# Start-up load order, a first down-projection operand split during the up phase, mixer pool reuse and the layer-norm shift on ScalarE in the two-layer trunk kernel

A Trainium2 kernel in Tile, reviewed for correctness before it was run.

## The reference

~~~python
import jax, jax.numpy as jnp
from jax import lax
import numpy as np
D_MODEL = 2048
BATCH = 1
SEQ = 256
DEPTH = 2
CHUNK = 64
A_HEAD_DIM = 128
A_WIDTH = D_MODEL // 2
A_HEADS = A_WIDTH // A_HEAD_DIM
A_LEFT_CHUNKS = 8
A_BAND = A_LEFT_CHUNKS + 1
A_MAX_REL = 256
B_WIDTH = D_MODEL - A_WIDTH
CONV_WIDTH = 3
C_BLOCK = 128
C_WIDTH = D_MODEL
C_GROUPS = 8
FFN_HIDDEN = -(-8 * D_MODEL // (3 * 256)) * 256
N_EVEN = (DEPTH + 1) // 2
N_ODD = DEPTH // 2
EPS = 1e-6
NEG_INF = -1e30
kernel_name = 'hybrid_chunk_attn_conv_gmlp_trunk'
def rms_norm(x, g):
    x32 = x.astype(jnp.float32)
    y = x32 * lax.rsqrt(jnp.mean(x32 * x32, axis=-1, keepdims=True) + EPS)
    return (y * g.astype(jnp.float32)).astype(x.dtype)
def layer_norm(x, g, b):
    x32 = x.astype(jnp.float32)
    mu = jnp.mean(x32, axis=-1, keepdims=True)
    xc = x32 - mu
    var = jnp.mean(xc * xc, axis=-1, keepdims=True)
    y = xc * lax.rsqrt(var + EPS) * g.astype(jnp.float32) + b.astype(jnp.float32)
    return y.astype(x.dtype)
def band_attention(q, k, v, rel_bias):
    bsz, seq, heads, dh = q.shape
    nc = seq // CHUNK
    qc = q.reshape(bsz, nc, CHUNK, heads, dh)
    pad = ((0, 0), (A_LEFT_CHUNKS * CHUNK, 0), (0, 0), (0, 0))
    kp = jnp.pad(k, pad).reshape(bsz, nc + A_LEFT_CHUNKS, CHUNK, heads, dh)
    vp = jnp.pad(v, pad).reshape(bsz, nc + A_LEFT_CHUNKS, CHUNK, heads, dh)
    band_idx = jnp.arange(nc)[:, None] + jnp.arange(A_BAND)[None, :]
    kb = kp[:, band_idx].reshape(bsz, nc, A_BAND * CHUNK, heads, dh)
    vb = vp[:, band_idx].reshape(bsz, nc, A_BAND * CHUNK, heads, dh)
    scores = jnp.einsum('bnqhd,bnkhd->bhnqk', qc, kb).astype(jnp.float32) * (dh ** -0.5)
    q_pos = jnp.arange(CHUNK)[:, None] + A_LEFT_CHUNKS * CHUNK
    k_pos = jnp.arange(A_BAND * CHUNK)[None, :]
    rel_idx = jnp.clip(q_pos - k_pos, -A_MAX_REL, A_MAX_REL) + A_MAX_REL
    bias = rel_bias.astype(jnp.float32)[:, rel_idx]
    scores = scores + bias[:, None]
    valid = jnp.repeat(band_idx >= A_LEFT_CHUNKS, CHUNK, axis=1)
    scores = jnp.where(valid[None, None, :, None, :], scores, NEG_INF)
    p = jax.nn.softmax(scores, axis=-1).astype(v.dtype)
    out = jnp.einsum('bhnqk,bnkhd->bnqhd', p, vb)
    return out.reshape(bsz, seq, heads * dh)
def gated_short_conv(b_gate, c_gate, h, conv_w):
    z = c_gate * h
    seq = z.shape[1]
    zp = jnp.pad(z, ((0, 0), (CONV_WIDTH - 1, 0), (0, 0)))
    y = conv_w[0] * zp[:, 0:seq]
    for j in range(1, CONV_WIDTH):
        y = y + conv_w[j] * zp[:, j:j + seq]
    return b_gate * y
def mixer_ab(h, w_in, rel_bias, conv_w, w_out):
    bsz, seq, _ = h.shape
    proj = h @ w_in
    cuts = [A_WIDTH, 2 * A_WIDTH, 3 * A_WIDTH, 3 * A_WIDTH + B_WIDTH, 3 * A_WIDTH + 2 * B_WIDTH]
    q, k, v, b_gate, c_gate, hv = jnp.split(proj, cuts, axis=-1)
    shp = (bsz, seq, A_HEADS, A_HEAD_DIM)
    attn = band_attention(q.reshape(shp), k.reshape(shp), v.reshape(shp), rel_bias)
    conv = gated_short_conv(b_gate, c_gate, hv, conv_w)
    return jnp.concatenate([attn, conv], axis=-1) @ w_out
def mixer_c(h, w_in, ln_g, ln_b, w_s, b_s, w_out):
    bsz, seq, _ = h.shape
    nb = seq // C_BLOCK
    z = jax.nn.gelu(h @ w_in, approximate=False)
    u, v = jnp.split(z, 2, axis=-1)
    v = layer_norm(v, ln_g, ln_b)
    pos = jnp.arange(C_BLOCK)
    mask = (pos[None, :] // CHUNK) <= (pos[:, None] // CHUNK)
    w_m = jnp.where(mask[None], w_s, jnp.zeros_like(w_s))
    vg = v.reshape(bsz, nb, C_BLOCK, C_GROUPS, C_WIDTH // C_GROUPS)
    s = jnp.einsum('gts,bnsgd->bntgd', w_m, vg) + jnp.transpose(b_s)[:, :, None]
    return (u * s.reshape(bsz, seq, C_WIDTH)) @ w_out
def swiglu(h, w_gate, w_up, w_down):
    return (jax.nn.silu(h @ w_gate) * (h @ w_up)) @ w_down
def setup_inputs(seed: int = 0) -> dict:
    key = jax.random.key(seed)
    ks = jax.random.split(key, 17)
    nrm = jax.random.normal
    f32 = jnp.float32
    in_ab = 3 * A_WIDTH + 3 * B_WIDTH
    return {
        'x': nrm(ks[0], (BATCH, SEQ, D_MODEL), f32),
        'mix_norm': 1.0 + 0.02 * nrm(ks[1], (DEPTH, D_MODEL), f32),
        'ab_w_in': nrm(ks[2], (N_EVEN, D_MODEL, in_ab), f32) * D_MODEL ** -0.5,
        'ab_rel_bias': 0.5 * nrm(ks[3], (N_EVEN, A_HEADS, 2 * A_MAX_REL + 1), f32),
        'ab_conv_w': nrm(ks[4], (N_EVEN, CONV_WIDTH, B_WIDTH), f32) * CONV_WIDTH ** -0.5,
        'ab_w_out': nrm(ks[5], (N_EVEN, A_WIDTH + B_WIDTH, D_MODEL), f32) * (A_WIDTH + B_WIDTH) ** -0.5,
        'c_w_in': nrm(ks[6], (N_ODD, D_MODEL, 2 * C_WIDTH), f32) * D_MODEL ** -0.5,
        'c_ln_g': 1.0 + 0.02 * nrm(ks[7], (N_ODD, C_WIDTH), f32),
        'c_ln_b': 0.02 * nrm(ks[8], (N_ODD, C_WIDTH), f32),
        'c_w_s': nrm(ks[9], (N_ODD, C_GROUPS, C_BLOCK, C_BLOCK), f32) * C_BLOCK ** -0.5,
        'c_b_s': 1.0 + 0.02 * nrm(ks[10], (N_ODD, C_GROUPS, C_BLOCK), f32),
        'c_w_out': nrm(ks[11], (N_ODD, C_WIDTH, D_MODEL), f32) * C_WIDTH ** -0.5,
        'ffn_norm': 1.0 + 0.02 * nrm(ks[12], (DEPTH, D_MODEL), f32),
        'ffn_w_gate': nrm(ks[13], (DEPTH, D_MODEL, FFN_HIDDEN), f32) * D_MODEL ** -0.5,
        'ffn_w_up': nrm(ks[14], (DEPTH, D_MODEL, FFN_HIDDEN), f32) * D_MODEL ** -0.5,
        'ffn_w_down': nrm(ks[15], (DEPTH, FFN_HIDDEN, D_MODEL), f32) * FFN_HIDDEN ** -0.5,
        'final_norm': 1.0 + 0.02 * nrm(ks[16], (D_MODEL,), f32),
    }
def reference(x, mix_norm, ab_w_in, ab_rel_bias, ab_conv_w, ab_w_out, c_w_in, c_ln_g, c_ln_b,
              c_w_s, c_b_s, c_w_out, ffn_norm, ffn_w_gate, ffn_w_up, ffn_w_down, final_norm):
    for layer in range(DEPTH):
        i = layer // 2
        h = rms_norm(x, mix_norm[layer])
        if layer % 2 == 0:
            x = x + mixer_ab(h, ab_w_in[i], ab_rel_bias[i], ab_conv_w[i], ab_w_out[i])
        else:
            x = x + mixer_c(h, c_w_in[i], c_ln_g[i], c_ln_b[i], c_w_s[i], c_b_s[i], c_w_out[i])
        h = rms_norm(x, ffn_norm[layer])
        x = x + swiglu(h, ffn_w_gate[layer], ffn_w_up[layer], ffn_w_down[layer])
    return rms_norm(x, final_norm)
_first_inputs = setup_inputs
def setup_inputs(seed=0):
    import zlib
    import numpy as np
    out = dict(_first_inputs(seed))
    spreads = {}
    factors = {'c_ln_g': 7.74, 'c_ln_b': 7.803, 'c_b_s': 6.871, 'ffn_norm': 3.279, 'final_norm': 2.903}
    for name, (base, spread) in spreads.items():
        noise = np.random.default_rng([zlib.crc32(name.encode()), seed]).standard_normal(out[name].shape)
        drawn = base * np.exp(spread * noise) if base else spread * noise
        out[name] = __import__('jax').numpy.asarray(drawn.astype(out[name].dtype))
    for name, factor in factors.items():
        out[name] = (out[name] * factor).astype(out[name].dtype)
    return out
_narrow_inputs = setup_inputs
def setup_inputs(seed=0):
    out = dict(_narrow_inputs(seed))
    wider = {'c_ln_g': 6.15, 'c_ln_b': 6.2, 'c_b_s': 6.16, 'final_norm': 3.27}
    for name, times in wider.items():
        mean = out[name].mean()
        out[name] = (mean + times * (out[name] - mean)).astype(out[name].dtype)
    return out
_drawn_inputs = setup_inputs
def setup_inputs(seed=0):
    import zlib
    import numpy as np
    out = dict(_drawn_inputs(seed))
    spreads = {}
    factors = {}
    for name, (base, spread) in spreads.items():
        noise = np.random.default_rng([zlib.crc32(name.encode()), seed]).standard_normal(out[name].shape)
        drawn = base * np.exp(spread * noise) if base else spread * noise
        out[name] = __import__('jax').numpy.asarray(drawn.astype(out[name].dtype))
    for name, factor in factors.items():
        out[name] = (out[name] * factor).astype(out[name].dtype)
    return out
~~~

## The kernel before

This version passed the check below.

~~~python
import heapq
from contextlib import ExitStack
import concourse.bass as bass
import concourse.tile as tile
from concourse import mybir
from concourse.masks import make_identity
from concourse._compat import with_exitstack
F32 = mybir.dt.float32
F32R = mybir.dt.float32r
AF = mybir.ActivationFunctionType
ALU = mybir.AluOpType
AX = mybir.AxisListType
PSUM = bass.MemoryType.PSUM
P = 128
S = 256
M = S // P
D = 2048
NB = 512
KD = D // P
CH = 64
HD = 128
NH = 8
AW = NH * HD
BW = D - AW
CONV = 3
FF = 5632
KF = FF // P
G = 8
GW = D // G
EPS = 1e-6
NEG = -1e30
CONST_PAD = 928
SMALL_PAD = 256
RIGHT_PAD = 992
RC = 4
RAW_BUFS = 3
W_BUFS = 2
LOAD_AHEAD = 4
PREP_AHEAD = 2
MIX = "NNSNSNSN"
WINDOWS = (
    "c0 c1 end_b gate s0 s1 : t2+2",
    "c0 c1 product s0 s1 : ha+1 la+1",
    "c0 c1 t1+2 s0 s1 : t2+2",
    "c0 c1 s0 s1 : ha+1 la+1",
    "c0 c1 t1+2 s0 s1 : t2+2",
    "c0 c1 s0 s1 : ha+1 la+1",
    "c0 c1 s0 s1 : first",
    "c0 c1 s0 s1 : end_a1 end_a2 t1+3",
)
S_FORMS, N_FORMS = 7, 6
A11, A12, A22, S1, S3, S2, S4 = range(S_FORMS)
NA21, NA11, NA12, NA22, NS3, NS5 = range(N_FORMS)
@with_exitstack
def trunk_kernel(
    ctx: ExitStack,
    tc: tile.TileContext,
    x, mix_norm, ab_w_in, ab_rel_bias, ab_conv_w, ab_w_out, c_w_in, c_ln_g, c_ln_b,
    c_w_s, c_b_s, c_w_out, ffn_norm, ffn_w_gate, ffn_w_up, ffn_w_down, final_norm, out,
):
    nc = tc.nc
    const = ctx.enter_context(tc.tile_pool(name="const", bufs=1))
    wpool = ctx.enter_context(tc.tile_pool(name="wpool", bufs=1))
    resid = ctx.enter_context(tc.tile_pool(name="resid", bufs=1))
    small = ctx.enter_context(tc.tile_pool(name="small", bufs=2))
    small.tile([P, SMALL_PAD // 4], F32, name="small_pad", bufs=1)
    right = ctx.enter_context(tc.tile_pool(name="right", bufs=1, side="right"))
    right.tile([P, RIGHT_PAD // 4], F32, name="right_pad")
    sides = {}
    def open_pool(name, side):
        es = ExitStack()
        pool = es.enter_context(tc.tile_pool(name=name, bufs=1, side=side, reuse_waits="tile"))
        sides[name] = es
        return pool
    def close_pool(*names):
        for name in names:
            sides.pop(name).close()
    xpool = [None]
    psum = ctx.enter_context(tc.tile_pool(name="psum", bufs=1, space=PSUM))
    def bank(i):
        return psum.tile([P, 512], F32, tag=f"b{i}", name=f"b{i}", bufs=1)
    turn = {"tp": 0, "ms": 0, "acc": 0}
    mixed = [False]
    def tp_bank():
        turn["tp"] += 1
        return bank(4 if mixed[0] else 4 + turn["tp"] % 2)
    def ms_bank():
        turn["ms"] += 1
        return bank(6 + turn["ms"] % 2)
    def acc_banks():
        turn["acc"] += 1
        return [bank(2 * (turn["acc"] % 2) + m) for m in range(M)]
    phases = []
    steps = []
    class Step:
        pass
    def add_step(kind, key, k0, first, last, src):
        st = Step()
        st.pi, st.kind, st.key, st.k0 = len(phases) - 1, kind, key, k0
        st.first, st.last, st.src = first, last, src
        steps.append(st)
    def phase(name, kt, blocks):
        phases.append(name)
        for w, c0, key in blocks:
            for k0 in range(0, kt, RC):
                add_step("std", key, k0, k0 == 0, k0 + RC == kt, [(w, c0)])
    def mixed_phase(name, kinds, blocks):
        phases.append(name)
        for left, right, key in blocks:
            for i, kind in enumerate(kinds):
                add_step(kind, key, 2 * i, i == 0, i == len(kinds) - 1, [left, right])
    w_in, w_out = ab_w_in[0], ab_w_out[0]
    ab_order = [0, 2, 4, 1, 3, 5, 8, 10, 6, 9, 11, 7]
    phase("ab_in", KD, [(w_in, c * NB, c) for c in ab_order])
    phase("ab_out", KD, [(w_out, c * NB, c) for c in range(D // NB)])
    def ffn_phases(i):
        mixed_phase(
            f"up{i}", MIX,
            [((ffn_w_gate[i], j * NB), (ffn_w_up[i], j * NB), j) for j in range(FF // NB)],
        )
        phase(f"down{i}", KF, [(ffn_w_down[i], c * NB, c) for c in range(D // NB)])
    ffn_phases(0)
    phase("c_in", KD, [(c_w_in[0], c * NB, c) for c in (4, 5, 6, 7, 0, 1, 2, 3)])
    phase("c_out", KD, [(c_w_out[0], c * NB, c) for c in range(D // NB)])
    ffn_phases(1)
    raws, parts, parts_a = {}, {}, {}
    mixw = [None]
    def load(t):
        if t >= len(steps) or t in raws:
            return
        s = steps[t]
        r = wpool.tile([P, RC, NB], F32, tag="raw", name="raw", bufs=RAW_BUFS)
        raws[t] = r
        def part(dst, w, c0, k, n):
            nc.sync.dma_start(
                dst, w[k * P : (k + n) * P, c0 : c0 + NB].rearrange("(k p) n -> p k n", p=P)
            )
        if s.kind != "std":
            for side, (w, c0) in enumerate(s.src):
                part(r[:, side::2, :], w, c0, s.k0, 2)
            return
        (w, c0), = s.src
        if t:
            part(r, w, c0, s.k0, RC)
        else:
            part(r[:, 0:2, :], w, c0, 0, 2)
            return lambda: part(r[:, 2:4, :], w, c0, 2, 2)
    def split(hi, lo, src):
        nc.scalar.copy(hi, src)
        nc.vector.tensor_tensor(out=lo, in0=src, in1=hi.bitcast(F32), op=ALU.subtract)
    def prep_a_hi(t):
        if t in parts_a:
            return
        hi = mixw[0].tile([P, 3, NB], F32R, tag="ha", name="ha")
        nc.scalar.copy(hi, raws[t][:, 1:4, :])
        parts_a[t] = (hi, None)
    def prep_a_lo(t):
        hi, lo = parts_a[t]
        if lo is None:
            lo = mixw[0].tile([P, 3, NB], F32R, tag="la", name="la")
            nc.vector.tensor_tensor(
                out=lo, in0=raws[t][:, 1:4, :], in1=hi.bitcast(F32), op=ALU.subtract
            )
            parts_a[t] = (hi, lo)
    def combine_first(t):
        if t in sums:
            return
        load(t)
        sums[t] = tt = mixw[0].tile([P, RC, NB], F32, tag="tt", name="tt")
        r = raws[t]
        nc.vector.tensor_tensor(
            out=tt[:, 0:2, :], in0=r[:, 0:3:2, :], in1=r[:, 1::-1, :], op=ALU.subtract
        )
    def combine_rest(t):
        if t in whole:
            return
        combine_first(t)
        whole.add(t)
        r, tt = raws[t], sums[t]
        for i in range(2):
            nc.vector.tensor_tensor(
                out=tt[:, 2 + i, :], in0=r[:, 2 + i, :], in1=tt[:, 2 * i, :], op=ALU.subtract
            )
    def cast_half(t, h):
        if t not in parts:
            load(t)
            hi = wpool.tile([P, RC, NB], F32R, tag="whi", name="whi", bufs=W_BUFS)
            lo = wpool.tile([P, RC, NB], F32R, tag="wlo", name="wlo", bufs=W_BUFS)
            parts[t] = (hi, lo)
        r = sums[t] if steps[t].kind == "S" else raws[t]
        nc.scalar.copy(parts[t][0][:, HALF[h], :], r[:, HALF[h], :])
    def low_part(t, h):
        hi, lo = parts[t]
        r = sums[t] if steps[t].kind == "S" else raws[t]
        sl = HALF[h]
        nc.vector.tensor_tensor(
            out=lo[:, sl, :], in0=r[:, sl, :], in1=hi[:, sl, :].bitcast(F32), op=ALU.subtract
        )
    def prep(t):
        if t >= len(steps) or t in parts:
            return
        load(t)
        if steps[t].kind == "S":
            combine_first(t)
            combine_rest(t)
        for h in "01":
            cast_half(t, h)
            low_part(t, h)
        if steps[t].kind == "S":
            prep_a_hi(t)
            prep_a_lo(t)
        if steps[t].pi in operand:
            operand[steps[t].pi].split(steps[t].k0 // RC)
    HALF = {"0": slice(0, 2), "1": slice(2, 4), "": slice(0, 4)}
    whole = set()
    sums = {}
    sums = {}
    operand = {}
    jobs, seq = [], [0]
    now = [0]
    def later(dt, fn):
        heapq.heappush(jobs, (now[0] + dt, seq[0], fn))
        seq[0] += 1
    xs = [resid.tile([P, M, NB], F32, tag=f"x{n}", name=f"x{n}") for n in range(4)]
    xv = x[0].rearrange("(m p) d -> p m d", p=P)
    def load_x(n, h=None):
        a, b = (0, NB) if h is None else (h * NB // 2, (h + 1) * NB // 2)
        nc.sync.dma_start(xs[n][:, :, a:b], xv[:, :, n * NB + a : n * NB + b])
    load_x(0, 0)
    NV = 4 * KD + CONV * (BW // P) + G
    stage = const.tile([NV, P], F32, name="stage")
    first = const.tile([KD, P], F32, name="first")
    vec = const.tile([P, NV], F32, name="vec")
    nc.scalar.dma_start(first, mix_norm[0].rearrange("(k p) -> k p", p=P))
    ident = const.tile([P, P], F32, name="ident")
    make_identity(nc, ident)
    mhalf = const.tile([P, M], F32, name="mhalf")
    const.tile([P, CONST_PAD // 4], F32, name="const_pad")
    nc.gpsimd.memset(mhalf, -0.5)
    vec_at = {}
    def load_vectors():
        rows = 0
        for key, src, n in (
            ("mix0", mix_norm[0].rearrange("(k p) -> k p", p=P), KD),
            ("ffn0", ffn_norm[0].rearrange("(k p) -> k p", p=P), KD),
            ("mix1", mix_norm[1].rearrange("(k p) -> k p", p=P), KD),
            ("ffn1", ffn_norm[1].rearrange("(k p) -> k p", p=P), KD),
            ("conv", ab_conv_w[0].rearrange("j (k p) -> (j k) p", p=P), CONV * (BW // P)),
            ("bs", c_b_s[0], G),
        ):
            nc.gpsimd.dma_start(stage[rows : rows + n, :], src)
            vec_at[key] = rows
            rows += n
    def transpose_vectors():
        pt = tp_bank()
        nc.tensor.transpose(out=pt[:, :NV], in_=stage, identity=ident[:NV, :NV])
        nc.vector.tensor_copy(vec, pt[:, :NV])
    def vcol(key, i):
        return vec[:, vec_at[key] + i : vec_at[key] + i + 1]
    class Norm:
        pass
    def new_norm(gain, mixed=False):
        st = Norm()
        st.mixed = mixed
        st.pool = xpool
        st.gain = gain
        st.cols = None
        st.ssq = small.tile([P, M, 4], F32, tag="ssq", name="ssq")
        st.hi, st.lo = {}, {}
        return st
    def squares(st, n):
        for m in range(M):
            junk = small.tile([P, NB], F32, tag="junk", name="junk", bufs=1)
            nc.scalar.activation(
                junk, xs[n][:, m, :], AF.Square, accum_out=st.ssq[:, m, n : n + 1]
            )
    def rsqrt(dst, src):
        nc.gpsimd.tensor_tensor(out=dst, in0=src, in1=mhalf[:, : src.shape[1]], op=ALU.pow)
    def finish_norm(st):
        ms = small.tile([P, M], F32, tag="ms", name="ms")
        nc.vector.tensor_reduce(out=ms, in_=st.ssq, op=ALU.add, axis=AX.X)
        nc.vector.tensor_scalar(
            out=ms, in0=ms, scalar1=1.0 / D, scalar2=EPS, op0=ALU.mult, op1=ALU.add
        )
        st.r = small.tile([P, M], F32, tag="rstd", name="rstd")
        rsqrt(st.r, ms)
    def split_to(hi, lo, src):
        nc.scalar.copy(hi, src)
        nc.vector.tensor_tensor(out=lo, in0=src, in1=hi.bitcast(F32), op=ALU.subtract)
    def transpose_pair(src, c0):
        pt = tp_bank()
        for j in range(2):
            for m in range(M):
                nc.tensor.transpose(
                    out=pt[:, j * S + m * P : j * S + (m + 1) * P],
                    in_=src[:, m, c0 + j * P : c0 + (j + 1) * P],
                    identity=ident,
                )
        return pt
    def gain_col(st, c):
        return vcol(st.gain, c) if st.cols is None else st.cols[:, c : c + 1]
    def x_transposes(st, n):
        if st.mixed:
            for i in (2 * n, 2 * n + 1):
                x_forms(st, xs[n], i)
            return
        hi = st.pool[0].tile([P, 4, S], F32R, tag=f"xh{n}", name=f"xh{n}")
        lo = st.pool[0].tile([P, 4, S], F32R, tag=f"xl{n}", name=f"xl{n}")
        for half in range(2):
            pt = transpose_pair(xs[n], half * 2 * P)
            cols = [4 * n + half * 2 + j for j in range(2)]
            for j, c in enumerate(cols):
                nc.scalar.activation(
                    hi[:, c % 4, :], pt[:, j * S : (j + 1) * S], AF.Copy, scale=gain_col(st, c)
                )
            for j, c in enumerate(cols):
                nc.vector.scalar_tensor_tensor(
                    out=lo[:, c % 4, :], in0=pt[:, j * S : (j + 1) * S], scalar=gain_col(st, c),
                    in1=hi[:, c % 4, :].bitcast(F32), op0=ALU.mult, op1=ALU.subtract,
                )
        st.hi[n], st.lo[n] = hi, lo
    def x_forms(st, src, i):
        pt = tp_bank()
        c0 = (2 * i % 4) * P
        for j, (kk, m) in enumerate(((0, 1), (0, 0), (1, 0), (1, 1))):
            nc.tensor.transpose(
                out=pt[:, j * P : (j + 1) * P], in_=src[:, m, c0 + kk * P : c0 + (kk + 1) * P],
                identity=ident,
            )
        f = st.pool[0].tile([P, 8, P], F32, tag="f", name="f")
        for kk in range(2):
            nc.scalar.activation(
                f[:, 2 * kk : 2 * kk + 2, :].rearrange("p a b -> p (a b)"),
                pt[:, kk * S : (kk + 1) * S], AF.Copy, scale=gain_col(st, 2 * i + kk),
            )
        def combine(dst, a, b, op):
            nc.vector.tensor_tensor(out=f[:, dst, :], in0=f[:, a, :], in1=f[:, b, :], op=op)
        if MIX[i] == "S":
            combine(4, 0, 3, ALU.add)
            combine(5, 1, 0, ALU.subtract)
            combine(6, 4, 1, ALU.subtract)
            combine(7, 2, 6, ALU.subtract)
            n, used = S_FORMS, f[:, 1:8, :]
        else:
            combine(slice(4, 6), slice(1, 3), slice(0, 4, 3), ALU.subtract)
            n, used = N_FORMS, f[:, 0:6, :]
        hi = st.pool[0].tile([P, n, P], F32R, tag=f"fh{i}", name=f"fh{i}")
        lo = st.pool[0].tile([P, n, P], F32R, tag=f"fl{i}", name=f"fl{i}")
        split(hi, lo, used)
        st.hi[i], st.lo[i] = hi, lo
    def residual_evac(st, n, ps):
        for m in range(M):
            nc.vector.tensor_tensor(
                out=xs[n][:, m, :], in0=xs[n][:, m, :], in1=ps[m], op=ALU.add
            )
        if st is None:
            return
        squares(st, n)
        later(2, lambda: x_transposes(st, n))
        if n == 3:
            finish_norm(st)
    class Cat:
        def __init__(self, pool, tag):
            self.pool, self.tag = pool, tag
            self.hi, self.lo = {}, {}
        def new(self, n):
            self.hi[n] = self.pool.tile([P, 4, S], F32R, tag=f"{self.tag}h{n}", name=f"{self.tag}h{n}")
            self.lo[n] = self.pool.tile([P, 4, S], F32R, tag=f"{self.tag}l{n}", name=f"{self.tag}l{n}")
    def jobs_due(t):
        now[0] = t
        while jobs and jobs[0][0] <= t:
            heapq.heappop(jobs)[2]()
    def three(ps, ah, al, bh, bl, start, stop):
        nc.tensor.matmul(ps, lhsT=ah, rhs=bh, start=start, stop=False)
        nc.tensor.matmul(ps, lhsT=ah, rhs=bl, start=False, stop=False)
        nc.tensor.matmul(ps, lhsT=al, rhs=bh, start=False, stop=stop)
    def std_half(ps, m, lhs, t, h):
        s = steps[t]
        hi, lo = parts[t]
        for kk in range(2 * h, 2 * h + 2):
            k = s.k0 + kk
            a = lhs.hi[k // 4][:, k % 4, m * P : (m + 1) * P]
            b = lhs.lo[k // 4][:, k % 4, m * P : (m + 1) * P]
            three(ps[m], a, b, hi[:, kk, :], lo[:, kk, :], s.first and kk == 0,
                  s.last and kk == RC - 1)
    def run(pi, lhs, evac, last=None):
        ps = None
        while cur[0] < len(steps) and steps[cur[0]].pi == pi:
            t = cur[0]
            s = steps[t]
            jobs_due(2 * t)
            if s.first:
                ps = acc_banks()
            if last and t == len(steps) - W_BUFS:
                for tt in range(t, len(steps)):
                    prep(tt)
                with tc.manual_schedule(engines={mybir.EngineType.PE}):
                    for m in range(M):
                        for tt in range(t, len(steps)):
                            for h in range(2):
                                std_half(ps, m, lhs, tt, h)
                        last(m, ps[m])
                now[0] = 2 * len(steps)
                cur[0] = len(steps)
                return
            for h in range(2):
                if h:
                    jobs_due(2 * t + 1)
                for m in range(M):
                    std_half(ps, m, lhs, t, h)
            end_step(t, lambda: evac(s.key, ps) if s.last else None)
    def end_step(t, evac):
        now[0] = 2 * t + 2
        del parts[t]
        cur[0] += 1
        evac()
        load(t + LOAD_AHEAD)
        prep(t + PREP_AHEAD)
    BANKS = {1: 6, 6: 7, 7: 5, 2: 0, 5: 1, 3: 2, 4: 3}
    PRODUCTS = {
        "S": ((5, S1, "b", 0), (7, S3, "b", 1), (6, S2, "b", 2), (4, A22, "b", 3),
              (1, A11, "a", 0), (2, A12, "a", 2), (3, S4, "a", 1)),
        "N": ((2, NA11, "b", 1), (2, NA12, "b", 3), (5, NA21, "b", 0), (5, NA22, "b", 2),
              (3, NS3, "b", 0), (3, NS5, "b", 2), (4, NA21, "b", 1), (4, NA22, "b", 3)),
    }
    def run_mixed(pi, lhs, ends, handover):
        mixed[0] = True
        order = ExitStack()
        lo_t = cur[0]
        hi_t = lo_t
        while hi_t < len(steps) and steps[hi_t].pi == pi:
            hi_t += 1
        n = len(MIX)
        ps, seen, left = {}, set(), {}
        block_end = [None]
        def window(t, text):
            for word in text.split():
                op, _, dt = word.partition("+")
                tt = t + int(dt or 1)
                if op in ("c0", "c1", "s0", "s1", "s"):
                    if tt < hi_t and tt not in done:
                        (cast_half if op[0] == "c" else low_part)(tt, op[1:])
                elif dt:
                    if tt < hi_t:
                        assert steps[tt].kind == "S"
                        {"t1": combine_first, "t2": combine_rest, "ha": prep_a_hi,
                         "la": prep_a_lo}[op](tt)
                elif block_end[0] and op in block_end[0]:
                    block_end[0].pop(op)()
        done = set(parts)
        for t in range(lo_t, hi_t):
            if t == lo_t + 2:
                order.enter_context(
                    tc.manual_schedule(
                        engines={mybir.EngineType.Activation, mybir.EngineType.DVE}
                    )
                )
            s = steps[t]
            i = s.k0 // 2
            pre, _, post = WINDOWS[i].partition(":")
            window(t, pre)
            jobs_due(2 * t)
            if s.first:
                seen = set()
                left = {}
                for kind in MIX:
                    for q in PRODUCTS[kind]:
                        left[q[0]] = left.get(q[0], 0) + 1
            for j, (q, fa, group, slot) in enumerate(PRODUCTS[s.kind]):
                if j == 4:
                    jobs_due(2 * t + 1)
                if q not in seen:
                    ps[q] = bank(BANKS[q])
                hi, lo = (parts_a if group == "a" else parts)[t]
                left[q] -= 1
                three(ps[q], lhs.hi[i][:, fa, :], lhs.lo[i][:, fa, :], hi[:, slot, :],
                      lo[:, slot, :], q not in seen, left[q] == 0)
                seen.add(q)
            now[0] = 2 * t + 2
            if i == MIX.rindex("S"):
                block_end[0] = ends(s.key, ps)
            window(t, post)
            parts_a.pop(t, None)
            del parts[t]
            cur[0] += 1
            load(t + LOAD_AHEAD)
            if t + 2 == hi_t:
                prep(t + 2)
        order.close()
        handover()
        prep(hi_t + 1)
        for op in ("end_b", "gate", "product"):
            block_end[0].pop(op)()
        mixed[0] = False
    cur = [0]
    order = ExitStack()
    order.enter_context(
        tc.manual_schedule(engines={mybir.EngineType.Activation, mybir.EngineType.DVE})
    )
    xpool[0] = open_pool("x_a", "left")
    st = new_norm("mix0")
    gain0 = const.tile([P, KD], F32, name="gain0")
    pt = tp_bank()
    nc.tensor.transpose(out=pt[:, :KD], in_=first, identity=ident[:KD, :KD])
    nc.vector.tensor_copy(gain0, pt[:, :KD])
    st.cols = gain0
    load_second = load(0)
    load_x(0, 1)
    load_second()
    load_x(1)
    hi0 = wpool.tile([P, RC, NB], F32R, tag="whi", name="whi", bufs=W_BUFS)
    lo0 = wpool.tile([P, RC, NB], F32R, tag="wlo", name="wlo", bufs=W_BUFS)
    for h in range(2):
        sl = slice(2 * h, 2 * h + 2)
        split(hi0[:, sl, :], lo0[:, sl, :], raws[0][:, sl, :])
        x_transposes(st, h)
    parts[0] = (hi0, lo0)
    prep(1)
    for n in (2, 3):
        load_x(n)
        later(2 * n - 3, lambda n=n: x_transposes(st, n))
    for n in range(4):
        later(3 + n, lambda n=n: squares(st, n))
    later(7, lambda: finish_norm(st))
    later(9, order.close)
    load_vectors()
    later(4, transpose_vectors)
    mpool = open_pool("mix_a", "left")
    cat = Cat(open_pool("cat", "right"), "cat")
    for n in range(4):
        cat.new(n)
    st_a = st
    grp = {}
    biases = {}
    def load_bias(g):
        bt = mpool.tile([P, 4, S], F32, tag="bias", name="bias")
        rb = ab_rel_bias[0]
        for j in range(4):
            row = rb[4 * g + j]
            src = bass.AP(row.tensor, row.offset + 129, [[1, P], [1, S]])
            nc.gpsimd.dma_start(bt[:, j, :], src)
        nc.gpsimd.memset(bt[0:CH, :, 0:CH], NEG)
        biases[g] = bt
    load_bias(0)
    def scaled(ps, dst):
        for m in range(M):
            nc.scalar.activation(dst[:, m, :], ps[m], AF.Copy, scale=st_a.r[:, m : m + 1])
    def qk_transposes(src, tag, g):
        dst = mpool.tile([P, 4, S], F32, tag=tag, name=tag)
        for half in range(2):
            pt = transpose_pair(src, half * 2 * P)
            nc.scalar.copy(dst[:, 2 * half : 2 * half + 2, :].rearrange("p a b -> p (a b)"), pt)
        grp[tag, g] = dst
    SECT = ((0, P, 0), (P, 2 * P, P))
    def scores(g, j):
        qT, kT, bt = grp["qT", g], grp["kT", g], biases[g]
        ps = ms_bank()
        sc = mpool.tile([P, 3 * P], F32, tag="sc", name="sc", bufs=3)
        mx = small.tile([P, M], F32, tag="mx", name="mx")
        sm = small.tile([P, M], F32, tag="sm", name="sm")
        for m in range(M):
            c0, w = m * P, (m + 1) * P
            nc.tensor.matmul(
                ps[:, c0 : c0 + w], lhsT=qT[:, j, m * P : (m + 1) * P], rhs=kT[:, j, 0:w],
                start=True, stop=True,
            )
        for m in range(M):
            c0, w = m * P, (m + 1) * P
            nc.vector.scalar_tensor_tensor(
                out=sc[:, c0 : c0 + w], in0=ps[:, c0 : c0 + w], scalar=HD ** -0.5,
                in1=bt[:, j, 0:w][:, ::-1], op0=ALU.mult, op1=ALU.add,
            )
            nc.vector.tensor_reduce(
                out=mx[:, m : m + 1], in_=sc[:, c0 : c0 + w], op=ALU.max, axis=AX.X, negate=True
            )
        for m in range(M):
            c0, w = m * P, (m + 1) * P
            nc.scalar.activation(
                sc[:, c0 : c0 + w], sc[:, c0 : c0 + w], AF.Exp, bias=mx[:, m : m + 1],
                accum_out=sm[:, m : m + 1],
            )
        nc.vector.reciprocal(out=sm, in_=sm)
        for m in range(M):
            c0, w = m * P, (m + 1) * P
            nc.vector.tensor_scalar(
                out=sc[:, c0 : c0 + w], in0=sc[:, c0 : c0 + w], scalar1=sm[:, m : m + 1],
                scalar2=None, op0=ALU.mult,
            )
        grp["p", g, j] = sc
    def probs_transposes(g, j):
        sc = grp["p", g, j]
        pt = tp_bank()
        for i in range(3):
            nc.tensor.transpose(
                out=pt[:, i * P : (i + 1) * P],
                in_=sc[:, (0, P, 2 * P)[i] : (0, P, 2 * P)[i] + P],
                identity=ident,
            )
        pT = mpool.tile([P, 3 * P], F32, tag="pT", name="pT", bufs=3)
        nc.scalar.copy(pT, pt[:, : 3 * P])
        grp["pT", g, j] = pT
    def attend(g, j):
        pT, v = grp["pT", g, j], grp["v", g]
        ps = ms_bank()
        nc.tensor.matmul(
            ps[:, 0:S], lhsT=v[:, 0, j * HD : (j + 1) * HD], rhs=pT[:, 0:S], start=True, stop=False
        )
        nc.tensor.matmul(
            ps[:, P:S], lhsT=v[:, 1, j * HD : (j + 1) * HD], rhs=pT[:, S : S + P],
            start=False, stop=True,
        )
        split_to(cat.hi[g][:, j, :], cat.lo[g][:, j, :], ps[:, 0:S])
    def attention(g):
        for j in range(4):
            later(1 + 2 * j, lambda j=j: scores(g, j))
            later(4 + 2 * j, lambda j=j: probs_transposes(g, j))
            later(6 + 2 * j, lambda j=j: attend(g, j))
    def conv_y(g):
        z = grp["z", g]
        ys = mpool.tile([P, 4, S], F32, tag="ys", name="ys")
        for half in range(2):
            pt = transpose_pair(z, half * 2 * P)
            zp = mpool.tile([P, 2, S + CONV - 1], F32, tag="zp", name="zp", bufs=2)
            nc.vector.memset(zp[:, :, 0 : CONV - 1], 0.0)
            nc.scalar.copy(zp[:, :, CONV - 1 :], pt.rearrange("p (a b) -> p a b", a=2))
            for j in range(2):
                kk = half * 2 + j
                f = 4 * g + kk
                y = ys[:, kk, :]
                nc.vector.tensor_scalar(
                    out=y, in0=zp[:, j, 0:S], scalar1=vcol("conv", f), scalar2=None, op0=ALU.mult
                )
                for i in range(1, CONV):
                    nc.vector.scalar_tensor_tensor(
                        out=y, in0=zp[:, j, i : i + S], scalar=vcol("conv", i * (BW // P) + f),
                        in1=y, op0=ALU.mult, op1=ALU.add,
                    )
        grp["y", g] = ys
    def conv_gate(g):
        b, ys = grp["b", g], grp["y", g]
        hi, lo = cat.hi[2 + g], cat.lo[2 + g]
        for half in range(2):
            pt = transpose_pair(b, half * 2 * P)
            cv = mpool.tile([P, 2, S], F32, tag="cv", name="cv", bufs=2)
            sl = slice(2 * half, 2 * half + 2)
            nc.vector.tensor_tensor(
                out=cv, in0=pt.rearrange("p (a b) -> p a b", a=2), in1=ys[:, sl, :], op=ALU.mult
            )
            nc.scalar.copy(hi[:, sl, :], cv)
            nc.vector.tensor_tensor(
                out=lo[:, sl, :], in0=cv, in1=hi[:, sl, :].bitcast(F32), op=ALU.subtract
            )
    def ab_in_evac(c, ps):
        kind, g = c // 2, c % 2
        if kind == 5:
            z = mpool.tile([P, M, NB], F32, tag="tok", name="z", bufs=3)
            cc = grp["c", g]
            for m in range(M):
                nc.vector.scalar_tensor_tensor(
                    out=z[:, m, :], in0=ps[m], scalar=st_a.r[:, m : m + 1], in1=cc[:, m, :],
                    op0=ALU.mult, op1=ALU.mult,
                )
            grp["z", g] = z
            later(2, lambda: conv_y(g))
            return
        if kind == 2:
            dst = mpool.tile([P, M, NB], F32, tag="v", name="v", bufs=2)
        else:
            dst = mpool.tile([P, M, NB], F32, tag="tok", name="tok", bufs=3)
        scaled(ps, dst)
        if kind == 0:
            later(2, lambda: qk_transposes(dst, "qT", g))
        elif kind == 1:
            later(2, lambda: qk_transposes(dst, "kT", g))
        elif kind == 2:
            grp["v", g] = dst
            attention(g)
            if g == 0:
                later(14, lambda: load_bias(1))
        elif kind == 3:
            grp["b", g] = dst
            later(2, lambda: conv_gate(g))
        else:
            grp["c", g] = dst
    def open_mixed():
        mixw[0] = open_pool("mixw", "left")
        xpool[0] = open_pool("forms", "left")
    def end_mix_a():
        close_pool("mix_a", "x_a")
        open_mixed()
    run(0, st, ab_in_evac)
    later(5, end_mix_a)
    st_f = new_norm("ffn0", mixed=True)
    run(1, cat, lambda n, ps: residual_evac(st_f, n, ps))
    close_pool("cat")
    class Hidden:
        def __init__(self, pool):
            self.pool, self.split_pool = pool, None
            self.f, self.hi, self.lo = {}, {}, {}
        def new(self, n):
            self.f[n] = self.pool.tile([P, 4, S], F32, tag=f"h{n}", name=f"h{n}")
            return self.f[n]
        def split(self, n):
            hi = self.split_pool.tile([P, 4, S], F32R, tag="jh", name="jh", bufs=2)
            lo = self.split_pool.tile([P, 4, S], F32R, tag="jl", name="jl", bufs=2)
            split(hi, lo, self.f[n])
            self.hi[n], self.lo[n] = hi, lo
    def ffn(pi, st, nst):
        fpool = open_pool("ffn", "right")
        hT = Hidden(fpool)
        left, right = {}, {}
        def h_transposes(j, h):
            t = hT.new(j)
            for half in range(2):
                pt = transpose_pair(h, half * 2 * P)
                nc.scalar.copy(
                    t[:, 2 * half : 2 * half + 2, :].rearrange("p a b -> p (a b)"), pt
                )
        def add(out, ps, other):
            nc.vector.tensor_tensor(out=out, in0=ps, in1=other, op=ALU.add)
        def ends(j, ps):
            ps = dict(ps)
            g = fpool.tile([P, M, NB], F32, tag="sg", name="sg")
            h = fpool.tile([P, M, NB], F32, tag="hh", name="hh")
            def first():
                nc.scalar.copy(h[:, 0, :], ps[1])
                add(g[:, 0, :], ps[6], h[:, 0, :])
                add(h[:, 1, :], ps[7], g[:, 0, :])
            def end_a1():
                add(h[:, 0, :], ps[2], h[:, 0, :])
            def end_a2():
                add(g[:, 0, :], ps[5], g[:, 0, :])
                add(g[:, 1, :], ps[5], h[:, 1, :])
            def end_b():
                add(g[:, 0, :], ps[3], g[:, 0, :])
                add(h[:, 1, :], ps[4], h[:, 1, :])
            def gate():
                for m in reversed(range(M)):
                    nc.scalar.activation(
                        g[:, m, :], g[:, m, :], AF.Silu, scale=st.r[:, m : m + 1]
                    )
            def product():
                for m in range(M):
                    nc.vector.scalar_tensor_tensor(
                        out=h[:, m, :], in0=h[:, m, :], scalar=st.r[:, m : m + 1],
                        in1=g[:, m, :], op0=ALU.mult, op1=ALU.mult,
                    )
                later(3, lambda: h_transposes(j, h))
            return dict(first=first, end_a1=end_a1, end_a2=end_a2, end_b=end_b, gate=gate,
                        product=product)
        def handover():
            close_pool("forms", "mixw")
            xpool[0] = open_pool("x_next", "left")
            hT.split_pool = open_pool("split", "left")
            operand[pi + 1] = hT
            hT.split(0)
        run_mixed(pi, st, ends, handover)
        if nst:
            run(pi + 1, hT, lambda n, ps: residual_evac(nst, n, ps))
        else:
            run(pi + 1, hT, final_evac, final_half)
        close_pool("split")
    def drain():
        while jobs:
            heapq.heappop(jobs)[2]()
    st_c = new_norm("mix1")
    ffn(2, st_f, st_c)
    close_pool("ffn")
    us_pool = open_pool("us", "right")
    mpool = open_pool("mix_c", "right")
    us = Cat(us_pool, "us")
    lng = mpool.tile([P, D], F32, name="lng")
    lnb = mpool.tile([P, D], F32, name="lnb")
    nc.gpsimd.dma_start(lng, c_ln_g[0:1, :].broadcast_to([P, D]))
    nc.gpsimd.dma_start(lnb, c_ln_b[0:1, :].broadcast_to([P, D]))
    ws = mpool.tile([P, G, P], F32, name="ws")
    nc.gpsimd.dma_start(ws, c_w_s[0].rearrange("g t s -> t g s"))
    wsT = mpool.tile([P, G, P], F32, name="wsT")
    vt = mpool.tile([P, M, D], F32, name="vt")
    vsum = small.tile([P, M, 4], F32, tag="vsum", name="vsum")
    gate = {}
    def mix_weights():
        for h in range(2):
            pt = tp_bank()
            for j in range(4):
                nc.tensor.transpose(
                    out=pt[:, j * P : (j + 1) * P], in_=ws[:, 4 * h + j, :], identity=ident
                )
            nc.scalar.copy(
                wsT[:, 4 * h : 4 * h + 4, :].rearrange("p a b -> p (a b)"), pt
            )
        nc.vector.memset(wsT[CH:P, :, 0:CH], 0.0)
    def layer_norm():
        mu = small.tile([P, M], F32, tag="mu", name="mu")
        var = small.tile([P, M], F32, tag="var", name="var")
        vq = small.tile([P, M, 4], F32, tag="vq", name="vq")
        nc.vector.tensor_reduce(out=mu, in_=vsum, op=ALU.add, axis=AX.X)
        nc.vector.tensor_scalar(
            out=mu, in0=mu, scalar1=-1.0 / D, scalar2=None, op0=ALU.mult
        )
        for n in range(4):
            for m in range(M):
                junk = small.tile([P, NB], F32, tag="junk", name="junk", bufs=1)
                nc.scalar.activation(
                    junk, vt[:, m, n * NB : (n + 1) * NB], AF.Square, bias=mu[:, m : m + 1],
                    accum_out=vq[:, m, n : n + 1],
                )
        nc.vector.tensor_reduce(out=var, in_=vq, op=ALU.add, axis=AX.X)
        nc.vector.tensor_scalar(
            out=var, in0=var, scalar1=1.0 / D, scalar2=EPS, op0=ALU.mult, op1=ALU.add
        )
        rs = small.tile([P, M], F32, tag="rs", name="rs")
        rsqrt(rs, var)
        for n in range(4):
            sl = slice(n * NB, (n + 1) * NB)
            def block(m, sl=sl):
                a = vt[:, m, sl]
                nc.vector.tensor_scalar(
                    out=a, in0=a, scalar1=mu[:, m : m + 1], scalar2=rs[:, m : m + 1],
                    op0=ALU.add, op1=ALU.mult,
                )
                nc.vector.tensor_tensor(out=a, in0=a, in1=lng[:, sl], op=ALU.mult)
                nc.vector.tensor_tensor(out=a, in0=a, in1=lnb[:, sl], op=ALU.add)
            for m in range(M):
                later(1 + 2 * n + m, lambda m=m, block=block: block(m))
    def spatial(n):
        res = []
        for m in range(M):
            ps = ms_bank()
            for j in range(2):
                g = 2 * n + j
                nc.tensor.matmul(
                    ps[:, j * GW : (j + 1) * GW], lhsT=wsT[:, g, :],
                    rhs=vt[:, m, g * GW : (g + 1) * GW], start=True, stop=True,
                )
            res.append(ps)
        gate[n] = res
    def us_transposes(n, u):
        us.new(n)
        for half in range(2):
            pt = transpose_pair(u, half * 2 * P)
            sl = slice(2 * half, 2 * half + 2)
            split_to(
                us.hi[n][:, sl, :], us.lo[n][:, sl, :], pt.rearrange("p (a b) -> p a b", a=2)
            )
    def c_in_evac(c, ps):
        if c >= 4:
            n = c - 4
            for m in range(M):
                nc.scalar.activation(
                    vt[:, m, n * NB : (n + 1) * NB], ps[m], AF.Gelu, scale=st_c.r[:, m : m + 1],
                    accum_out=vsum[:, m, n : n + 1],
                )
            if n == 0:
                later(1, mix_weights)
            if n == 3:
                layer_norm()
                later(6, lambda: spatial(0))
            return
        u = mpool.tile([P, M, NB], F32, tag="u", name="u", bufs=2)
        for m in range(M):
            nc.scalar.activation(u[:, m, :], ps[m], AF.Gelu, scale=st_c.r[:, m : m + 1])
        for m in range(M):
            for j in range(2):
                a = u[:, m, j * GW : (j + 1) * GW]
                nc.vector.scalar_tensor_tensor(
                    out=a, in0=gate[c][m][:, j * GW : (j + 1) * GW], scalar=vcol("bs", 2 * c + j),
                    in1=a, op0=ALU.add, op1=ALU.mult,
                )
        later(2, lambda: us_transposes(c, u))
        if c < 3:
            later(5, lambda: spatial(c + 1))
    def end_mix_c():
        close_pool("mix_c", "x_next")
        open_mixed()
    run(4, st_c, c_in_evac)
    later(5, end_mix_c)
    st_g = new_norm("ffn1", mixed=True)
    run(5, us, lambda n, ps: residual_evac(st_g, n, ps))
    close_pool("us")
    fin = new_norm(None)
    fgs, outs = {}, {}
    part = small.tile([P, M], F32, tag="ms", name="part")
    def gain_rows(n):
        fg = xpool[0].tile([P, NB], F32, tag=f"fg{n}", name=f"fg{n}")
        nc.gpsimd.dma_start(
            fg,
            final_norm.rearrange("(o d) -> o d", o=1)[:, n * NB : (n + 1) * NB].broadcast_to([P, NB]),
        )
        fgs[n] = fg
    def final_evac(n, ps):
        residual_evac(None, n, ps)
        squares(fin, n)
        gain_rows(n)
        o = xpool[0].tile([P, M, NB], F32, tag=f"o{n}", name=f"o{n}")
        for m in range(M):
            nc.vector.tensor_tensor(
                out=o[:, m, :], in0=xs[n][:, m, :], in1=fgs[n], op=ALU.mult
            )
        outs[n] = o
        if n == 2:
            gain_rows(3)
            nc.vector.tensor_reduce(out=part, in_=fin.ssq[:, :, 0:3], op=ALU.add, axis=AX.X)
            nc.vector.tensor_scalar(
                out=part, in0=part, scalar1=1.0 / D, scalar2=EPS, op0=ALU.mult, op1=ALU.add
            )
    def final_half(m, ps):
        x3 = xs[3][:, m, :]
        nc.vector.tensor_tensor(out=x3, in0=x3, in1=ps, op=ALU.add)
        junk = small.tile([P, NB], F32, tag="junk", name="junk", bufs=1)
        nc.scalar.activation(junk, x3, AF.Square, accum_out=fin.ssq[:, m, 3:4])
        ms = small.tile([P, 1], F32, tag="fms", name="fms")
        nc.vector.tensor_scalar(
            out=ms, in0=fin.ssq[:, m, 3:4], scalar1=1.0 / D, scalar2=part[:, m : m + 1],
            op0=ALU.mult, op1=ALU.add,
        )
        r = small.tile([P, 1], F32, tag="fr", name="fr")
        rsqrt(r, ms)
        for n in range(4):
            dst = out[0, m * P : (m + 1) * P, n * NB : (n + 1) * NB]
            if n == 3:
                nc.vector.scalar_tensor_tensor(
                    out=x3, in0=x3, scalar=r, in1=fgs[3], op0=ALU.mult, op1=ALU.mult
                )
                nc.sync.dma_start(dst, x3)
            elif n == 0:
                o = outs[n][:, m, :]
                nc.vector.tensor_scalar(out=o, in0=o, scalar1=r, scalar2=None, op0=ALU.mult)
                nc.sync.dma_start(dst, o)
            else:
                o = outs[n][:, m, :]
                nc.scalar.activation(o, o, AF.Copy, scale=r)
                nc.scalar.dma_start(dst, o)
    ffn(6, st_g, None)
    drain()
    close_pool("x_next", "ffn")
_INS = ['x', 'mix_norm', 'ab_w_in', 'ab_rel_bias', 'ab_conv_w', 'ab_w_out', 'c_w_in', 'c_ln_g',
        'c_ln_b', 'c_w_s', 'c_b_s', 'c_w_out', 'ffn_norm', 'ffn_w_gate', 'ffn_w_up', 'ffn_w_down',
        'final_norm']
_OUTS = [((1, 256, 2048), 'float32')]
def kernel(**inputs):
    import numpy as _np
    import concourse.bacc as _bacc
    import concourse.tile as _tile
    from concourse import mybir as _mybir
    from concourse.bass_utils import run_bass_kernel_spmd as _run
    nc = _bacc.Bacc("TRN2", target_bir_lowering=False, num_devices=1)
    arrays, args = {}, []
    for name in _INS:
        a = _np.ascontiguousarray(inputs[name])
        arrays[f"in_{name}_dram"] = a
        args.append(nc.dram_tensor(f"in_{name}_dram", a.shape, _mybir.dt.from_np(a.dtype), kind="ExternalInput").ap())
    for i, (shape, dtype) in enumerate(_OUTS):
        dt = _mybir.dt.from_np(_np.dtype(dtype))
        args.append(nc.dram_tensor(f"out_{i}_dram", shape, dt, kind="ExternalOutput").ap())
    with _tile.TileContext(nc, schedule_with_timeline_sim=True) as tc:
        trunk_kernel(tc, *args)
    r = _run(nc, [arrays], core_ids=[0])
    got = tuple(r.results[0][f"out_{i}_dram"] for i in range(len(_OUTS)))
    return got[0]
~~~

## The change

The change shortens the kernel's start by loading weights and activations in finer interleaved pieces, and by splitting the first weight tile between the transposes of `x`. It removes a stall at the hand-over from each gate/up phase to its down projection. The first hidden block is split into high and low parts during the last up step, in the free `tt` slot of `mixw`, which now stays open across the layers. To make room, `ws` shares the slots of `u`. The layer-norm centring and scaling move from VectorE to one ScalarE activation per block.

~~~diff
--- before.py
+++ after.py
@@ -142,9 +142,10 @@
         (w, c0), = s.src
         if t:
             part(r, w, c0, s.k0, RC)
         else:
-            part(r[:, 0:2, :], w, c0, 0, 2)
+            for k in range(2):
+                part(r[:, k : k + 1, :], w, c0, k, 1)
             return lambda: part(r[:, 2:4, :], w, c0, 2, 2)
     def split(hi, lo, src):
         nc.scalar.copy(hi, src)
         nc.vector.tensor_tensor(out=lo, in0=src, in1=hi.bitcast(F32), op=ALU.subtract)
@@ -298,16 +299,18 @@
                 )
         return pt
     def gain_col(st, c):
         return vcol(st.gain, c) if st.cols is None else st.cols[:, c : c + 1]
-    def x_transposes(st, n):
+    def x_transposes(st, n, halves=(0, 1)):
         if st.mixed:
             for i in (2 * n, 2 * n + 1):
                 x_forms(st, xs[n], i)
             return
-        hi = st.pool[0].tile([P, 4, S], F32R, tag=f"xh{n}", name=f"xh{n}")
-        lo = st.pool[0].tile([P, 4, S], F32R, tag=f"xl{n}", name=f"xl{n}")
-        for half in range(2):
+        if n not in st.hi:
+            st.hi[n] = st.pool[0].tile([P, 4, S], F32R, tag=f"xh{n}", name=f"xh{n}")
+            st.lo[n] = st.pool[0].tile([P, 4, S], F32R, tag=f"xl{n}", name=f"xl{n}")
+        hi, lo = st.hi[n], st.lo[n]
+        for half in halves:
             pt = transpose_pair(xs[n], half * 2 * P)
             cols = [4 * n + half * 2 + j for j in range(2)]
             for j, c in enumerate(cols):
                 nc.scalar.activation(
@@ -317,9 +320,8 @@
                 nc.vector.scalar_tensor_tensor(
                     out=lo[:, c % 4, :], in0=pt[:, j * S : (j + 1) * S], scalar=gain_col(st, c),
                     in1=hi[:, c % 4, :].bitcast(F32), op0=ALU.mult, op1=ALU.subtract,
                 )
-        st.hi[n], st.lo[n] = hi, lo
     def x_forms(st, src, i):
         pt = tp_bank()
         c0 = (2 * i % 4) * P
         for j, (kk, m) in enumerate(((0, 1), (0, 0), (1, 0), (1, 1))):
@@ -422,9 +424,9 @@
               (1, A11, "a", 0), (2, A12, "a", 2), (3, S4, "a", 1)),
         "N": ((2, NA11, "b", 1), (2, NA12, "b", 3), (5, NA21, "b", 0), (5, NA22, "b", 2),
               (3, NS3, "b", 0), (3, NS5, "b", 2), (4, NA21, "b", 1), (4, NA22, "b", 3)),
     }
-    def run_mixed(pi, lhs, ends, handover):
+    def run_mixed(pi, lhs, ends, at_end, handover):
         mixed[0] = True
         order = ExitStack()
         lo_t = cur[0]
         hi_t = lo_t
@@ -457,8 +459,10 @@
                 )
             s = steps[t]
             i = s.k0 // 2
             pre, _, post = WINDOWS[i].partition(":")
+            if t + 1 == hi_t:
+                at_end()
             window(t, pre)
             jobs_due(2 * t)
             if s.first:
                 seen = set()
@@ -507,18 +511,25 @@
     load_second = load(0)
     load_x(0, 1)
     load_second()
     load_x(1)
+    for n in (1, 2):
+        load(n)
+        load_x(n + 1)
     hi0 = wpool.tile([P, RC, NB], F32R, tag="whi", name="whi", bufs=W_BUFS)
     lo0 = wpool.tile([P, RC, NB], F32R, tag="wlo", name="wlo", bufs=W_BUFS)
-    for h in range(2):
-        sl = slice(2 * h, 2 * h + 2)
-        split(hi0[:, sl, :], lo0[:, sl, :], raws[0][:, sl, :])
-        x_transposes(st, h)
+    def first_split(a, b):
+        split(hi0[:, a:b, :], lo0[:, a:b, :], raws[0][:, a:b, :])
+    x_transposes(st, 0, (0,))
+    first_split(0, 1)
+    first_split(1, 2)
+    x_transposes(st, 0, (1,))
+    first_split(2, 4)
+    x_transposes(st, 1)
     parts[0] = (hi0, lo0)
+    load(3)
     prep(1)
     for n in (2, 3):
-        load_x(n)
         later(2 * n - 3, lambda n=n: x_transposes(st, n))
     for n in range(4):
         later(3 + n, lambda n=n: squares(st, n))
     later(7, lambda: finish_norm(st))
@@ -540,9 +551,9 @@
             src = bass.AP(row.tensor, row.offset + 129, [[1, P], [1, S]])
             nc.gpsimd.dma_start(bt[:, j, :], src)
         nc.gpsimd.memset(bt[0:CH, :, 0:CH], NEG)
         biases[g] = bt
-    load_bias(0)
+    later(6, lambda: load_bias(0))
     def scaled(ps, dst):
         for m in range(M):
             nc.scalar.activation(dst[:, m, :], ps[m], AF.Copy, scale=st_a.r[:, m : m + 1])
     def qk_transposes(src, tag, g):
@@ -681,14 +692,12 @@
             grp["b", g] = dst
             later(2, lambda: conv_gate(g))
         else:
             grp["c", g] = dst
-    def open_mixed():
+    def end_mix_a():
+        close_pool("mix_a", "x_a")
         mixw[0] = open_pool("mixw", "left")
         xpool[0] = open_pool("forms", "left")
-    def end_mix_a():
-        close_pool("mix_a", "x_a")
-        open_mixed()
     run(0, st, ab_in_evac)
     later(5, end_mix_a)
     st_f = new_norm("ffn0", mixed=True)
     run(1, cat, lambda n, ps: residual_evac(st_f, n, ps))
@@ -699,9 +708,15 @@
             self.f, self.hi, self.lo = {}, {}, {}
         def new(self, n):
             self.f[n] = self.pool.tile([P, 4, S], F32, tag=f"h{n}", name=f"h{n}")
             return self.f[n]
+        def split_first(self):
+            both = mixw[0].tile([P, 2, 4, S], F32R, tag="tt", name="j0")
+            self.hi[0], self.lo[0] = both[:, 0], both[:, 1]
+            split(self.hi[0], self.lo[0], self.f[0])
         def split(self, n):
+            if n in self.hi:
+                return
             hi = self.split_pool.tile([P, 4, S], F32R, tag="jh", name="jh", bufs=2)
             lo = self.split_pool.tile([P, 4, S], F32R, tag="jl", name="jl", bufs=2)
             split(hi, lo, self.f[n])
             self.hi[n], self.lo[n] = hi, lo
@@ -748,14 +763,13 @@
                 later(3, lambda: h_transposes(j, h))
             return dict(first=first, end_a1=end_a1, end_a2=end_a2, end_b=end_b, gate=gate,
                         product=product)
         def handover():
-            close_pool("forms", "mixw")
+            close_pool("forms")
             xpool[0] = open_pool("x_next", "left")
             hT.split_pool = open_pool("split", "left")
             operand[pi + 1] = hT
-            hT.split(0)
-        run_mixed(pi, st, ends, handover)
+        run_mixed(pi, st, ends, hT.split_first, handover)
         if nst:
             run(pi + 1, hT, lambda n, ps: residual_evac(nst, n, ps))
         else:
             run(pi + 1, hT, final_evac, final_half)
@@ -772,9 +786,9 @@
     lng = mpool.tile([P, D], F32, name="lng")
     lnb = mpool.tile([P, D], F32, name="lnb")
     nc.gpsimd.dma_start(lng, c_ln_g[0:1, :].broadcast_to([P, D]))
     nc.gpsimd.dma_start(lnb, c_ln_b[0:1, :].broadcast_to([P, D]))
-    ws = mpool.tile([P, G, P], F32, name="ws")
+    ws = mpool.tile([P, G, P], F32, tag="u", name="ws", bufs=2)
     nc.gpsimd.dma_start(ws, c_w_s[0].rearrange("g t s -> t g s"))
     wsT = mpool.tile([P, G, P], F32, name="wsT")
     vt = mpool.tile([P, M, D], F32, name="vt")
     vsum = small.tile([P, M, 4], F32, tag="vsum", name="vsum")
@@ -810,15 +824,16 @@
             out=var, in0=var, scalar1=1.0 / D, scalar2=EPS, op0=ALU.mult, op1=ALU.add
         )
         rs = small.tile([P, M], F32, tag="rs", name="rs")
         rsqrt(rs, var)
+        shift = small.tile([P, M], F32, tag="shift", name="shift")
+        nc.vector.tensor_tensor(out=shift, in0=mu, in1=rs, op=ALU.mult)
         for n in range(4):
             sl = slice(n * NB, (n + 1) * NB)
             def block(m, sl=sl):
                 a = vt[:, m, sl]
-                nc.vector.tensor_scalar(
-                    out=a, in0=a, scalar1=mu[:, m : m + 1], scalar2=rs[:, m : m + 1],
-                    op0=ALU.add, op1=ALU.mult,
+                nc.scalar.activation(
+                    a, a, AF.Identity, bias=shift[:, m : m + 1], scale=rs[:, m : m + 1]
                 )
                 nc.vector.tensor_tensor(out=a, in0=a, in1=lng[:, sl], op=ALU.mult)
                 nc.vector.tensor_tensor(out=a, in0=a, in1=lnb[:, sl], op=ALU.add)
             for m in range(M):
@@ -871,9 +886,9 @@
         if c < 3:
             later(5, lambda: spatial(c + 1))
     def end_mix_c():
         close_pool("mix_c", "x_next")
-        open_mixed()
+        xpool[0] = open_pool("forms", "left")
     run(4, st_c, c_in_evac)
     later(5, end_mix_c)
     st_g = new_norm("ffn1", mixed=True)
     run(5, us, lambda n, ps: residual_evac(st_g, n, ps))
@@ -932,9 +947,9 @@
                 nc.scalar.activation(o, o, AF.Copy, scale=r)
                 nc.scalar.dma_start(dst, o)
     ffn(6, st_g, None)
     drain()
-    close_pool("x_next", "ffn")
+    close_pool("x_next", "mixw", "ffn")
 _INS = ['x', 'mix_norm', 'ab_w_in', 'ab_rel_bias', 'ab_conv_w', 'ab_w_out', 'c_w_in', 'c_ln_g',
         'c_ln_b', 'c_w_s', 'c_b_s', 'c_w_out', 'ffn_norm', 'ffn_w_gate', 'ffn_w_up', 'ffn_w_down',
         'final_norm']
 _OUTS = [((1, 256, 2048), 'float32')]
~~~

## The check

The check is the build for the chip, then a run in the instruction-level simulator with its race detector on. The run must end, and the outputs must be finite and agree with the reference within bounds. The ways it can end:

A. it passes
B. a data race: two accesses to the same memory (SBUF, PSUM or DRAM) that nothing orders, a PSUM bank conflict among them
C. a semaphore race: a wait that different increments can meet, or an increment or clear that is not ordered with a wait and can change what the wait sees
D. deadlock or hang: instructions wait on each other for ever, whether the build finds the cycle, the simulator stops, or the run times out
E. NaN or inf turns up in an output or on the way
F. wrong values: finite, but they differ from the reference by more than the check allows
G. a read of memory that was never written or still holds another tile's data, or an access out of bounds
H. the build refuses the kernel: no space, an operand or instruction that the hardware rules do not allow, or a check of the builder such as low-precision accumulation
I. the chip stops the program with an error

## The review, before the run

**Start-up.** `load(0)`, `load(1)` and `load(2)` fill the three `raw` slots. `load(3)` takes the slot of step 0 and is written after `first_split(2, 4)`. After that, `load(t + LOAD_AHEAD)` always reuses a tile that has already been prepared. `x_transposes` with `halves` fills both halves of `xh0`/`xl0` before any matmul reads them. The ACT and DVE orders under `manual_schedule` contain no cycle. Safe.

**Bias.** `later(6, lambda: load_bias(0))` runs at t=3. The first `scores(0, ...)` follows block `c=4`, which ends at t=11. Safe.

**Space.** Per partition, the left base is about 79.8 KB including the new `shift`.
- FFN up: 79.8 + `mixw` 20.5 + forms 56.3 + right 54.2, about 210.8 KB.
- Mixer C: 79.8 + 20.5 + `x_next` 32.8 + right 78.8 (with `ws` under tag `u`), about 211.9 KB.

The Trainium skill's SBUF page gives about 208 KiB usable, which is 212,992 bytes. Both peaks fit, narrowly. Pools close last-in first-out on each side.

**Layer norm.** `mu` holds the negated mean, so `rs*x + mu*rs` equals `(x + mu)*rs`. Safe.

**`split_first`.** The `tt` tile of the last S step is fully read in the windows before the last step, and `t1+3` is skipped past `hi_t`. The new tile `[P, 2, 4, S]` is 8192 bytes, the same as `tt`. `hT.f[0]` was written blocks earlier. Nothing else takes `tt` until the next FFN. Safe.

**Least trusted place: `Hidden.split`.** It now begins `if n in self.hi: return`. The down phase has four column blocks of eleven steps each (`KF`=44, `RC`=4). `prep` calls `operand[...].split(steps[t].k0 // RC)` on every step, so n runs 0..10 four times. The tiles come from `tag="jh", ... bufs=2` and `tag="jl", ... bufs=2`. Before the change each call made a fresh pair, so two slots were enough.

With the guard, n=0 correctly stays in `tt`. But n=1..10 are stored in `self.hi` during block 0, and nothing ever deletes them. In blocks 1, 2 and 3 the guard returns at once. `std_half` then reads `lhs.hi[k // 4]`, which is block 0's tile. Ten `jh` tiles and ten `jl` tiles must therefore live until block 3, in two slots each.

A tile is released only after all its accessors:
- `jh` for n=1 and n=2 hold both slots, and their last readers are matmuls of block 3.
- `jh` for n=3 cannot be written until one of them is released.
- Block 0's step-3 matmuls wait for that `jh`, and they hold the `whi`/`wlo` pair of step 3.
- `whi` and `wlo` have `W_BUFS = 2` and are first written in code order. Step 5's pair needs step 3's slot, so weights for step 12 (block 1, n=1) can never be prepared.
- The block-1 readers of n=1 therefore cannot run first, and reordering PE work does not help.

This is a closed wait: `jh`[3] → release of `jh`[1] → later-block matmuls → `whi` slots → block-0 step-3 matmul → `jh`[3]. The slot scheduler should find it when the kernel is built, in the first FFN's down phase. Were the slots recycled despite the late readers, the same line would instead give reads of another tile's bytes. The guard needed to skip only n=0.

Chances: A 2%, B 1%, C 1%, D 85%, E 1%, F 3%, G 4%, H 3%, I 0%.

Forecast: D

## The result

The version deadlocked.

~~~text
DeadlockException: Deadlock detected!
Tile jh_6423 (needed by I-6425, InstTensorCopy from kernel.py::150) is waiting for a slot of tag 'jh' (without tag= or offset=, a tile's tag is its name) of pool 'split' (bufs=2); all of that tag's slots are held by jh_6330, jh_6374.
Tile whi_6489 (needed by I-6491, InstTensorCopy from kernel.py::192) is waiting for a slot of tag 'whi' (without tag= or offset=, a tile's tag is its name) of pool 'wpool' (bufs=2); all of that tag's slots are held by whi_6417, whi_6453.
Tile raw_6523 (needed by I-6524, InstDMACopy from kernel.py::135) is waiting for a slot of tag 'raw' (without tag= or offset=, a tile's tag is its name) of pool 'wpool' (bufs=3); all of that tag's slots are held by raw_6415, raw_6451, raw_6487.
If the tiles on a line above must be live at the same time, raise bufs= for their tag or give some of them another tag.
  line 971, in kernel: with _tile.TileContext(nc, schedule_with_timeline_sim=True) as tc:
~~~

## The repair

A later version passed the same check. Against the failing version:

~~~diff
--- before.py
+++ after.py
@@ -714,8 +714,6 @@
             self.hi[0], self.lo[0] = both[:, 0], both[:, 1]
             split(self.hi[0], self.lo[0], self.f[0])
         def split(self, n):
-            if n in self.hi:
-                return
             hi = self.split_pool.tile([P, 4, S], F32R, tag="jh", name="jh", bufs=2)
             lo = self.split_pool.tile([P, 4, S], F32R, tag="jl", name="jl", bufs=2)
             split(hi, lo, self.f[n])
~~~

## Why

The fault is the two lines added to `Hidden.split`: `if n in self.hi:` and `return`.

In a down phase, `prep` calls `operand[steps[t].pi].split(steps[t].k0 // RC)`. With `KF` = 44 and `RC` = 4, n runs 0..10 in each of the four column blocks, save that block 0 makes no call for n = 0, because its first step is prepared before the operand is set. Before the change every call made a new `jh`/`jl` pair, so a pair was read by one step only. With the guard, n = 1..10 are split once, in block 0. Blocks 1, 2 and 3 read the same tiles through `lhs.hi[k // 4]`. A tile is released after its last accessor, so ten pairs must live until block 3, in `bufs=2`.

The numbers can be counted out. Call the first down step 0.

- `prep(hi_t + 1)` splits n = 1. The code then issues 6 instructions for `end_b`, `gate` and `product`, 2 bank tiles, 24 matmuls of step 0, the load of step 4 and the preparation of step 2. That puts the next `jh` 44 numbers later, and 6374 − 6330 = 44. So `jh_6330` is n = 1 and `jh_6374` is n = 2.
- The next gap is a plain step's 36 plus the 13 entries of the last `h_transposes`. 6423 − 6374 = 49, so `jh_6423` is n = 3.
- `whi_6417` comes from the same `prep` as `jh_6423`, so it is step 3. `whi_6453` is step 4 and `whi_6489` is step 5.
- Loads run two steps ahead of preparation, so the held `raw` tiles are steps 5, 6 and 7, and `raw_6523` is step 8.

In code order the holders n = 1 and n = 2 come first, and the waiter n = 3 follows. The wait then closes:

1. `jh_6423` needs the slot of n = 1 or n = 2. Their remaining readers include the matmuls of steps 12 and 13, in block 1.
2. Those matmuls need `whi` tiles, which come after `whi_6489` in the order of first writes.
3. `whi_6489` needs the slot of step 3 or step 4. Step 3's is freed only after step 3's matmuls, and they read `jh_6423`. Step 4's matmuls need the n = 4 pair, which comes after `jh_6423` in the same tag.

The `raw` line follows from this: the step 5 tile is read by the cast into `whi_6489`. The `whi` and `raw` counts are not the cause.

The repair deletes the guard and nothing else. Each call again makes a fresh pair and rebinds `self.hi[n]`, so a pair's readers end with its own step and two slots suffice. This cures the fault.

No guard is needed for n = 0 either. In `run_mixed`, `prep(t + 2)` prepares step 0 before `handover` sets `operand[pi + 1]`, so block 0 keeps the tile made by `split_first`. Blocks 1 to 3 split `self.f[0]` again.

All other changed lines stand unaltered in the passing version and have nothing to do with the deadlock: the load order, the late `load_bias`, `split_first`, `ws` under tag `u`, the `Identity` activation, and `mixw` kept open.

The message's advice to raise `bufs` would need ten slots per tag, 81,920 bytes for `jh` and `jl` together in place of 16,384. With the review's sums (79.8 + 20.5 + 32.8 + 54.2 KB) that is about 269 KB per partition, more than the space available. Not run.

The message does not name the layer. Both FFNs use this code, and the first is reached first. How the guarded version would behave with enough slots is not shown.

## On a chip

No harm on a chip arises from this version, because the tool message comes out of the build at `with _tile.TileContext(...)` and no program is produced. This rests on the tool message; nothing shown tells what the chip would do with such a schedule.

## The review in hindsight

The review was right, and the message matches its chain. The deciding step was to count the calls, "n runs 0..10 four times" (strictly 1..10 in block 0, which does not alter the argument), and set the later blocks' reads of `self.hi` against `bufs=2`. It then followed the wait through `whi`. "Step 5's pair needs step 3's slot" agrees with `whi_6489` waiting on `whi_6417` and `whi_6453`, and "`jh` for n=3" agrees with `jh_6423`.

One remark is not what the repair did: "The guard needed to skip only n=0." The passing version has no guard at all. The order in `run_mixed` shows why: `prep(t + 2)` runs before `handover` sets `operand[pi + 1]`, so block 0's first step never reaches `split`. A guard for n = 0 alone would save three splits per FFN; whether it passes is not run.

The items marked safe stand unchanged in the version that passed.

## What to carry to other kernels

When a change turns "make a fresh tile each time" into "make it once and keep it", recount how many tiles of that tag must be live together and compare with `bufs`. An early return on a dictionary lookup can be such a change: the tile's last reader moves from this step to the last loop trip that uses the key. When the builder lists several waiting tags, place each tile at its step first. Here `whi` and `raw` had enough slots, and of the listed tags only `jh` had gained longer-lived tiles; `jl`, which the message does not list, had gained them too.
